# A change to a kernel

A Trainium2 kernel in raw Bass. Each change is traced through the code before it is run; then its result is given, and at the end why.

## The inputs

From the reference program:

~~~python
D_MODEL = 1024
BATCH = 1
SEQ = 256
DEPTH = 2
N_META = 16
NORM_EPS = 1e-6
RWKV_HEADS = 8
RWKV_HEAD_DIM = 64
RWKV_WIDTH = RWKV_HEADS * RWKV_HEAD_DIM
LORA_W = 64
LORA_A = 64
LORA_G = 128
RWKV_IN = 3 * RWKV_WIDTH + LORA_W + LORA_A + LORA_G
GN_EPS = 64e-5
LRU_BLOCKS = 8
LRU_BLOCK = 64
LRU_WIDTH = LRU_BLOCKS * LRU_BLOCK
CONV_WIDTH = 4
LRU_C = 8.0
EVEN_IN = RWKV_IN + 2 * LRU_WIDTH
EVEN_MIX = RWKV_WIDTH + LRU_WIDTH
GLA_HEADS = 4
GLA_DK = 128
GLA_DV = 256
GLA_KEY_WIDTH = GLA_HEADS * GLA_DK
GLA_VAL_WIDTH = GLA_HEADS * GLA_DV
GLA_LORA = 16
GLA_TAU = 16.0
GLA_CHUNK = 64
ODD_IN = 2 * GLA_KEY_WIDTH + 2 * GLA_VAL_WIDTH + GLA_LORA
N_GROUPS = 4
EXPERTS_PER_GROUP = 8
N_EXPERTS = N_GROUPS * EXPERTS_PER_GROUP
TOP_K = 2
EXPERT_FF = 256
N_EVEN = (DEPTH + 1) // 2
N_ODD = DEPTH // 2
kernel_name = 'hybrid_rwkv7_rglru_gla_hmoe'
~~~

The reference program's inputs, by name, type and shape:

~~~text
x: float32 [1, 256, 1024]
meta: float32 [16, 1024]
e_norm: float32 [1, 1024]
e_w_in: float32 [1, 1024, 2816]
e_mu: float32 [1, 1792]
e_decay0: float32 [1, 512]
e_decay_up: float32 [1, 64, 512]
e_iclr0: float32 [1, 512]
e_iclr_up: float32 [1, 64, 512]
e_gate_up: float32 [1, 128, 512]
e_k_k: float32 [1, 512]
e_k_a: float32 [1, 512]
e_r_k: float32 [1, 512]
e_ln_g: float32 [1, 512]
e_ln_b: float32 [1, 512]
e_conv_w: float32 [1, 4, 512]
e_conv_b: float32 [1, 512]
e_lru_wa: float32 [1, 8, 64, 64]
e_lru_ba: float32 [1, 512]
e_lru_wx: float32 [1, 8, 64, 64]
e_lru_bx: float32 [1, 512]
e_lru_lambda: float32 [1, 512]
e_w_out: float32 [1, 1024, 1024]
o_norm: float32 [1, 1024]
o_w_in: float32 [1, 1024, 3088]
o_g_up: float32 [1, 16, 512]
o_g_b: float32 [1, 512]
o_head_gain: float32 [1, 1024]
o_w_out: float32 [1, 1024, 1024]
m_norm: float32 [2, 1024]
m_w_group: float32 [2, 1024, 4]
m_b_group: float32 [2, 4]
m_w_router: float32 [2, 1024, 32]
m_b_router: float32 [2, 32]
m_w_gate: float32 [2, 32, 1024, 256]
m_w_up: float32 [2, 32, 1024, 256]
m_w_down: float32 [2, 32, 256, 1024]
final_norm: float32 [1024]
~~~

## The kernel

This version passes the check below. Parts that the changes do not touch are left out, as marked.

~~~python
from contextlib import ExitStack
import concourse.bass as bass
from concourse import mybir
ALU = mybir.AluOpType
ACT = mybir.ActivationFunctionType
AXX = mybir.AxisListType.X
F32 = mybir.dt.float32
BF16 = mybir.dt.bfloat16
I32 = mybir.dt.int32
U32 = mybir.dt.uint32
P = 128
D = 1024
KD = D // P
META = 16
SEQ = 256
T = META + SEQ
L = 64
NC = 5
TP = NC * L
PAD = TP - T
# ... lines 21 to 23 left out
O_IN = 3088
NE = 32
# ... lines 26 to 31 stand in the diff
TILES = [(META, P), (META + P, P), (0, META)]
PV = {}
# ... lines 34 to 38 left out
    _at += _rows
NPV = _at
# ... lines 41 to 47 stand in the diff
            return ctx.enter_context(nc.sbuf_tensor(name, shape, dt))
        def sem(name):
            return ctx.enter_context(nc.semaphore(name))
        ps = ctx.enter_context(nc.psum_tensor("ps", [P, 8, 512], F32))
        RA = sb("RA", [P, 12288])
        W = sb("W", [P, 21 * SLAB])
        U = sb("U", [P, 8192])
        hT = sb("hT", [P, KD, T])
        ident = sb("ident", [P, P])
# ... lines 57 to 59 left out
        before = sb("before", [P, P])
# ... lines 61 to 67 left out
        slam = sb("slam", [P, 8, 4])
        omka = sb("omka", [P, 4])
        epsb = sb("epsb", [P, 2])
# ... lines 71 to 78 stand in the diff
                n *= d
            v = W[:, first * SLAB:first * SLAB + n]
# ... lines 81 to 84 left out
        S = {}
        def s(name):
            if name not in S:
                S[name] = sem(name)
            return S[name]
# ... lines 90 to 98 left out
        X, XT, YY = (arr(i, NC, 4, L) for i in (3, 4, 5))
# ... lines 100 to 123 left out
        PT = arr(14, 3, 4, L)
# ... lines 125 to 129 left out
        sqG = arr(10, 8, T)
        elast = sb("elast", [P, 4, NC])
# ... lines 132 to 154 stand in the diff
        rsM = rt(T)
        LG = rt(3, NG + NE)
        BI = rt(NG + NE)
        gmax, gsum, v1, v2, w1, w2 = (rt(3) for _ in range(6))
        eg, ohg, sg4 = rt(3, NG), rt(3, NG), rt(3, NG)
# ... lines 160 to 177 stand in the diff
        @block.sync
        def _(sp):
            sp_passes = {-1: 0}
            for n, (t0, cnt) in enumerate(TILES):
                src = a["x"][0, t0 - META:t0 - META + cnt, :] if t0 else a["meta"]
                sp.dma_start(xtok[0:cnt, n, :], src).then_inc(s("ld_x"), 16)
            w_in = a["e_w_in"][0].rearrange("(p k) c -> p k c", k=KD)
            for g in range(11):
                if g >= 6:
                    sp.wait_ge(s("proj_done"), 2 * (g - 5))
                c0 = E_TILES[2 * g] * P
                sp.dma_start(wring[:, g % 6], w_in[:, :, c0:c0 + 2 * P]).then_inc(s(f"ld_w{g % 6}"), 16)
            sp.wait_ge(s("h_ready"), 5)
            sp.dma_start(wout, a["e_w_out"][0].rearrange("(k p) d -> p k d", p=P)).then_inc(s("ld_wout"), 16)
            def experts(y):
# ... lines 193 to 215 stand in the diff
            sp.wait_ge(s("pe_end"), 1)
            w_o = a["o_w_in"][0].rearrange("(p k) c -> p k c", k=KD)
            for g, (c0, w) in enumerate(O_GROUPS):
                if g >= 6:
                    sp.wait_ge(s("o_grp"), g - 5)
# ... lines 221 to 227 stand in the diff
            for n in range(2):
                sp.wait_ge(s("out_set"), n + 1)
                sp.dma_start(out[0, n * P:(n + 1) * P, :], yrow[:, n, 0, :]).then_inc(s("st_out"), 16)
            sp.wait_ge(s("st_out"), 32)
        @block.scalar
        def _(act):
            act_passes = {-1: 0}
            n_link = [0]
            def link(ins):
                n_link[0] += 1
                ins.then_inc(s("act_chain"), 1)
                act.wait_ge(s("act_chain"), n_link[0])
# ... lines 240 to 265 left out
            def evac(n):
                m = E_TILES[n]
                act.wait_ge(s("proj_done"), n + 1)
                src = ps[:, n % 4, 0:T]
                if 14 <= m < 18:
                    dst = xb[:, m - 14, 3:T + 3]
                elif m >= 18:
                    dst = gb[:, m - 18]
                else:
# ... lines 275 to 279 left out
                    dst = raw[:, i % 4, 1:T + 1]
# ... lines 281 to 339 left out
            for n in range(5 * NC):
                act.wait_ge(s("y_done"), n + 1)
                nc.scalar.activation(YY[:, n % NC], ps[:, 4 + n % 2, 0:256].rearrange("p (j v) -> p j v", j=4),
                                     ACT.Copy).then_inc(s("y_evac"), 1)
            for c in range(NC):
# ... lines 345 to 351 left out
                nc.scalar.activation(oT[:, :, c * L:(c + 1) * L], ps[:, 2, 0:256].rearrange("p (j v) -> p j v", j=4),
                                     ACT.Copy).then_inc(s("o_evac"), 1)
# ... lines 354 to 366 left out
            def experts(y):
                p0 = act_passes[y - 1]
# ... lines 369 to 371 left out
                act.dma_start(BI[:, 0:NG], a["m_b_group"][y:y + 1, :].broadcast_to([P, NG])).then_inc(s("ld_bi"), 16)
                act.dma_start(BI[:, NG:], a["m_b_router"][y:y + 1, :].broadcast_to([P, NE])).then_inc(s("ld_bi"), 16)
# ... lines 374 to 413 stand in the diff
            act.dma_start(gupO[:, :], a["o_g_up"][0]).then_inc(s("ld_gupO"), 16)
            norm(2, xnO, rsO, ("h_ready", 10))
            for n in range(29):
                act.wait_ge(s("oproj"), n + 1)
                b = ps[:, n % 4]
                if n == 0:
                    args = (gdT, b[0:16, 0:T], ACT.Copy)
                elif n < 5:
                    args = (qO[:, n - 1, PAD:TP], b[:, 0:T], ACT.Copy)
                elif n < 9:
                    args = (kO[:, n - 5, PAD:TP], b[:, 0:T], ACT.Copy)
                elif n < 21:
                    g, t = (n - 9) // 3, (n - 9) % 3
                    rows = 64 if t == 2 else P
                    args = (Vo[0:rows, t, g * 256:(g + 1) * 256], b[0:rows, 0:256], ACT.Copy)
                else:
                    args = (rr[:, n - 21], b[:, 0:T], ACT.Silu)
# ... lines 431 to 476 left out
        def _(pool):
            pool_passes = {-1: 0}
            n_link = [0]
            def link(ins):
                n_link[0] += 1
                ins.then_inc(s("pool_chain"), 1)
                pool.wait_ge(s("pool_chain"), n_link[0])
            def keep(dst, src, pattern, base, mult=1, op=ALU.is_ge):
                link(pool.affine_select(out=dst, in_=src, pattern=pattern, compare_op=op, fill=0.0, base=base,
                                        channel_multiplier=mult))
# ... lines 487 to 489 left out
            pool.sem_inc(s("consts"), 1)
# ... lines 491 to 500 left out
            for h in range(2):
                r = slice(64 * h, 64 * h + 64)
                for lev in range(6):
                    m = 1 << lev
                    nb = L // (2 * m)
                    dst = m_lev[r, lev, :].rearrange("p (b x r) -> p b x r", x=2, r=m)[:, :, 1, :]
                    one = ones[r, 0:nb * m].rearrange("p (b r) -> p b r", r=m)
                    keep(dst, one, [[-2 * m, nb], [0, m]], 0)
# ... lines 509 to 546 stand in the diff
        @block.tensor
        def _(pe):
# ... lines 549 to 559 left out
            pe.transpose(ps[:, 5, 0:NPV], pvr[0:NPV, :], ident[0:NPV, 0:NPV]).then_inc(s("pv_tr"), 1)
# ... lines 561 to 687 left out
            def out_proj(y):
                pe.wait_ge(s("ld_wout"), 16 * (y + 1))
                pe.wait_ge(s("mix_ready"), y + 1)
                for m in range(KD):
                    if m >= 4:
                        pe.wait_ge(s("res_add"), KD * y + m - 3)
# ... lines 694 to 701 left out
            def experts(y):
                p0 = pe_passes[y - 1]
# ... lines 704 to 722 left out
                for n, t in enumerate(terms):
                    for i, (lhs, rhs) in enumerate(t):
                        ins = pe.matmul(ps[:, 7, n * NE:(n + 1) * NE], lhs, rhs, start=(i == 0), stop=(i == len(t) - 1))
# ... lines 726 to 784 stand in the diff
                        pe.wait_ge(s("y_sum"), n + 1)
# ... lines 786 to 791 left out
                else:
                    pe.wait_ge(s("y_sum"), 4)
                    for n, (t0, cnt) in enumerate(TILES[:2]):
                        for k in range(KD):
# ... lines 796 to 801 stand in the diff
                return
# ... lines 803 to 806 left out
            for g, (c0, w) in enumerate(O_GROUPS):
# ... lines 808 to 817 left out
                for j, (rows, n, lhs, rhs) in enumerate(todo):
# ... lines 819 to 824 left out
                    if j == len(todo) - 1:
                        pe.wait_ge(s("oproj"), unit)
                        pe.sem_inc(s("o_grp"), 1)
# ... lines 828 to 883 left out
        def _(v):
            v_passes = {-1: 0}
            n_link = [0]
            def link(ins):
                n_link[0] += 1
                ins.then_inc(s("dve_chain"), 1)
                v.wait_ge(s("dve_chain"), n_link[0])
# ... lines 891 to 1039 left out
            for n in range(5 * NC):
# ... lines 1041 to 1047 left out
                tt(XT[:, c], XT[:, c], z[:, 1], ALU.subtract).then_inc(s("z_used"), 1)
                if lev < 5:
                    v.wait_ge(s("z_used"), n + 1)
                    v.sem_inc(s("x_set"), 1)
            v.wait_ge(s("pm_done"), NC)
            v.memset(ST, 0.0).then_inc(s("st_set"), 1)
            for c in range(NC):
# ... lines 1055 to 1058 left out
                tt(ST, STn, dlast[:, :, c:c + 1].to_broadcast([P, 4, L]), ALU.mult).then_inc(s("st_set"), 1)
# ... lines 1060 to 1066 left out
            for j in range(4):
                v.wait_ge(s("aux_evac"), 34 + j)
                link(v.reciprocal(root[:, j, 0:T], root[:, j, 0:T]))
                link(tt(oT[:, j, PAD:TP], oT[:, j, PAD:TP], root[:, j, 0:T], ALU.mult))
                link(v.tensor_scalar(oT[:, j, PAD:TP], oT[:, j, PAD:TP], col("ln_g", j), col("ln_b", j), ALU.mult, ALU.add))
# ... lines 1072 to 1083 stand in the diff
                for k in range(KD):
                    stt(out=dst[:, k], in0=hT[:, k], scalar=gains[:, gain, k:k + 1], in1=scratch,
                        op0=ALU.mult, op1=ALU.mult).then_inc(s("xn"), 1)
            def wide3(x, n):
# ... lines 1088 to 1101 stand in the diff
                for n, (_, cnt) in enumerate(TILES):
                    ins = tt(LG[0:cnt, n], ps[0:cnt, 6, n * 36:n * 36 + 36], BI[0:cnt], ALU.add)
                link(ins)
                link(v.tensor_reduce(gmax, LG[:, :, 0:NG], AXX, ALU.max))
                tt(eg, LG[:, :, 0:NG], wide3(gmax, NG), ALU.subtract).then_inc(s("route_in"), 1)
# ... lines 1107 to 1114 left out
                tt(w2, v2, v1, ALU.subtract).then_inc(s("route_in"), 1)
# ... lines 1116 to 1123 left out
                for o, oh in ((O1, oh1), (O2, oh2)):
                    for g in range(NG):
                        ins = tt(o[:, :, 8 * g:8 * g + 8], oh, ohg[:, :, g:g + 1].to_broadcast([P, 3, 8]), ALU.mult)
                link(ins)
                tt(AA, O1, O2, ALU.add).then_inc(s("A_set"), 1)
# ... lines 1129 to 1195 stand in the diff
                        continue
                    v.wait_ge(s(f"ld_y{n}"), 32 * (y + 1))
# ... lines 1198 to 1201 left out
            for i in range(5):
                v.wait_ge(s("h_tr"), i + 6)
                if i < 4:
                    t0 = TILES[i // 2][0]
                    k0 = 4 * (i % 2)
                    dst, src = hT[:, k0:k0 + 4, t0:t0 + P], ps[:, i, :].rearrange("p (k t) -> p k t", k=4)
                else:
                    dst, src = hT[:, :, 0:META], ps[:, 4, 0:P].rearrange("p (k t) -> p k t", k=8)
                tt(dst, dst, src, ALU.add).then_inc(s("h_ready"), 1)
# ... lines 1211 to 1220 left out
            v.sem_inc(s("opads"), 1)
# ... lines 1222 to 1226 left out
            v.tensor_tensor_scan(flat(CU), reset[:, :], flat(LA), 0.0, ALU.mult, ALU.add).then_inc(s("cu_set"), 1)
# ... lines 1228 to 1247 left out
            def pt_add(i):
                v.wait_ge(s("pt_done"), i + 1)
                mask = id64[:, :] if i == 0 else m_lev[:, 6 - i]
                for rows, sl, bk, n in ((slice(0, P), slice(0, 2), 2 * (i % 2), 8), (slice(0, 64), slice(2, 3), 2 * (i % 2) + 1, 4)):
                    dst = (PT if i == 0 else PTt)[rows, sl].rearrange("p s h t -> p (s h) t")
# ... lines 1253 to 1313 left out
def kernel(**inputs):
# ... lines 1315 to 1318 left out
    arrays, args = {}, {}
    for name in _INS:
        x = _np.ascontiguousarray(inputs[name])
# ... lines 1322 to 1329 stand in the diff
~~~

## The check

Each version is built for the chip and then run in the instruction-level simulator with its race detector on. The run must end, and the outputs must be finite and agree with the reference within bounds. A version can fail by a data race, a semaphore race, a deadlock, NaN or inf, wrong values, a read of memory that it has not written, or a refusal by the build. The simulator fills memory that was never written with NaN and refuses most reads of bytes that still belong to an earlier tile. The race detector takes semaphore waits and drains, with what follows from them, as order. Queue order serves between TensorE's matmuls and transposes, except in the row-tile case below; on another engine it does not order a compute instruction's write after an earlier compute instruction's read, whatever the distance. It also counts as data races, when nothing orders them, two engines on one PSUM bank and 32-partition quadrant, reads included; two matmuls from different row tiles of one tiling mode into one bank and quadrant; and two Pool instructions in which different Q7 cores both read or both write the same 16 partitions, the cores being counted from each operand's start partition. A wait on an engine's compute instruction covers its earlier compute instructions. Most reads of SBUF or PSUM bytes last written under another tensor's name are refused, padding included.

## Change 1, to the kernel above

~~~diff
--- before.py
+++ after.py
@@ -26,6 +26,7 @@
 NG = 4
 FF = 256
 NPAIR = NE // 2
+NIT = NPAIR // 2
 SLOTS = 64
 SLAB = 4 * TP
 FAR = 4096.0
@@ -41,7 +42,7 @@
 O_GROUPS = [(2048, 16), (0, 256), (256, 256), (512, 256), (768, 256)] + [(1024 + 256 * i, 256) for i in range(4)] \
     + [(2064 + 256 * i, 256) for i in range(4)]
 E_TILES = [14, 15, 16, 17, 18, 19, 20, 21, 12, 13, 4, 5, 6, 7, 0, 1, 2, 3, 8, 9, 10, 11]
-def program(nc, a, out, xn_dram, y_dram, upto=9):
+def program(nc, a, out, y_dram, upto=9):
     ctx = ExitStack()
     with ctx:
         def sb(name, shape, dt=F32):
@@ -71,8 +72,12 @@
         dlast = sb("dlast", [P, 4, NC])
         wr = sb("wr", [P, KD, NG + NE])
         np_i = sb("np_i", [P, 2], I32)
-        iota_i = sb("iota_i", [P, SLOTS], I32)
+        iota_b = sb("iota_b", [P, SLOTS], BF16)
+        rev = sb("rev", [P, 8])
+        lims = sb("lims", [P, 5])
         tok_i = sb("tok_i", [P, 3], I32)
+        tok_l = sb("tok_l", [P, 3], I32)
+        tokp = sb("tokp", [P, 2, 3])
         def arr(first, *dims):
             n = 1
             for d in dims:
@@ -132,23 +137,31 @@
         gupO = sb("gupO", [16, 4 * P])
         PLACE = {1: (0, 0), 2: (0, 1), 3: (1, 0), 4: (1, 1), 0: (2, 0)}
         slot_w = [RA[:, 0:12288].rearrange("p (e w) -> p e w", e=2), W[:, 0:12288].rearrange("p (e w) -> p e w", e=2)]
-        xrow = U[:, 0:3 * D].rearrange("p (t d) -> p t d", t=3)
-        yst = U[:, 0:2 * D].rearrange("p (s d) -> p s d", s=2)
-        xg = U[:, 3072:5120].rearrange("p (s d) -> p s d", s=2)
-        xgT = U[:, 5120:7168].rearrange("p (s k t) -> p s k t", s=2, k=KD)
-        sil, hid = U[:, 7168:7424], U[:, 7424:7680]
-        hidT = U[:, 7680:7936].rearrange("p (k t) -> p k t", k=2)
-        R = W[:, 12288:18432].rearrange("p (t e c) -> p t e c", t=3, e=NE)
+        xpart = U[:, 0:3072].bitcast(BF16).rearrange("p (t x d) -> p t x d", t=2, x=3)
+        xmeta = U[0:96, 3072:3584].bitcast(BF16)
+        xgT = U[:, 3584:5632].rearrange("p (k t) -> p k t", k=KD)
+        sil, hid = U[:, 5632:5888], U[:, 5888:6144]
+        hidT = U[:, 6144:6400].rearrange("p (k t) -> p k t", k=2)
+        Rb = U[:, 6400:6656].bitcast(BF16).rearrange("p (t c) -> p t c", t=2)
+        Rm = U[0:96, 6656:6784].bitcast(BF16)
+        tbs = U[:, 6784:6806].rearrange("p (b x) -> p b x", b=2)
+        sel = U[:, 6806:6814].rearrange("p (b x) -> p b x", b=2)
+        ix = U[:, 6816:6818]
+        inext, icur = (U[:, i:i + 2].bitcast(U32) for i in (6820, 6822))
+        wnext, wcur = U[:, 6824:6826], U[:, 6826:6828]
+        yst = W[:, 12288:14336].rearrange("p (s d) -> p s d", s=2)
+        rest = W[:, 14336:17408].rearrange("p (u d) -> p u d", u=6)
         yrow = W[:, 12288:18432].rearrange("p (t x d) -> p t x d", t=3, x=2)
         at = [18432]
         def rt(*dims, dt=F32):
             n = 1
             for d in dims:
                 n *= d
-            v = W[:, at[0]:at[0] + n]
-            at[0] += n
+            w = n if dt != BF16 else (n + 1) // 2
+            v = W[:, at[0]:at[0] + w]
+            at[0] += w
             if dt != F32:
-                v = v.bitcast(dt)
+                v = v.bitcast(dt)[:, 0:n]
             names = " ".join("abcd"[:len(dims)])
             return v.rearrange(f"p ({names}) -> p {names}", **{"abcd"[i]: d for i, d in enumerate(dims)}) \
                 if len(dims) > 1 else v
@@ -160,18 +173,9 @@
         pe4 = rt(3, NG, 8)
         el, oh1, oh2, s8 = (rt(3, 8) for _ in range(4))
         O1, O2, AA, WT, RM = (rt(3, NE) for _ in range(5))
-        cnt = rt(NE)
-        io = rt(SLOTS)
-        tokf = rt(3)
-        lims, cmp5 = rt(5), rt(5)
-        cmx = rt(1)
-        VV = rt(3, NPAIR, 6)
-        TB = rt(NPAIR, 6)
-        K2, WS, GI, SI = (rt(NPAIR) for _ in range(4))
-        GU, SU = rt(NPAIR, dt=U32), rt(NPAIR, dt=U32)
-        gc = [rt(1, dt=U32) for _ in range(2)]
-        sc = [rt(1, dt=U32) for _ in range(2)]
-        wc = [rt(1) for _ in range(2)]
+        RMx = rt(NE)
+        cmp5, cmx = rt(5), rt(1)
+        VV = rt(3, NPAIR, 12, dt=BF16)
         fnb = arr(0, D)
         fss = rt(2)
         assert at[0] <= 19 * SLAB
@@ -193,23 +197,27 @@
                 p0 = sp_passes[y - 1]
                 gate, up = (a[key][y].rearrange("e (p k) f -> p e (k f)", k=KD) for key in ("m_w_gate", "m_w_up"))
                 down = a["m_w_down"][y].rearrange("e (p k) d -> p e (k d)", k=2)
-                def pair(slot, i, uses):
-                    sp.wait_ge(s(f"wfree{slot}"), uses)
-                    sp.dma_start(slot_w[slot][:, :, 0:2048], gate[:, bass.ds(2 * i, 2), :]).then_inc(s(f"ld_gu{slot}"), 16)
-                    sp.dma_start(slot_w[slot][:, :, 2048:4096], up[:, bass.ds(2 * i, 2), :]).then_inc(s(f"ld_gu{slot}"), 16)
-                    sp.dma_start(slot_w[slot][:, :, 4096:6144], down[:, bass.ds(2 * i, 2), :]).then_inc(s(f"ld_d{slot}"), 16)
-                with sp.Fori(0, NPAIR // 2) as n:
+                def pair(slot, i, it):
+                    sp.wait_ge(s("gu_done"), 2 * it + slot + 1)
+                    sp.dma_start(slot_w[slot][:, :, 0:2048], gate[:, bass.ds(i, 2), :]).then_inc(s(f"ld_gu{slot}"), 16)
+                    sp.dma_start(slot_w[slot][:, :, 2048:4096], up[:, bass.ds(i, 2), :]).then_inc(s(f"ld_gu{slot}"), 16)
+                    sp.wait_ge(s("rows_done"), 2 * it + slot + 1)
+                    sp.dma_start(slot_w[slot][:, :, 4096:6144], down[:, bass.ds(i, 2), :]).then_inc(s(f"ld_d{slot}"), 16)
+                first = p0 * NIT
+                pair(0, 0, first)
+                sp.wait_ge(s("res_add"), KD * (y + 1))
+                pair(1, 2, first)
+                with sp.Fori(1, NIT) as n:
                     for slot in range(2):
-                        pair(slot, 2 * n + slot, n + p0 * (NPAIR // 2) + 1 + y)
+                        pair(slot, 4 * n + 2 * slot, n + first)
                 sp.wait_ge(s("npass"), y + 1)
                 passes = sp_passes[y] = sp.value_load(np_i[0:1, y:y + 1], min_val=1, max_val=5)
                 with sp.If(passes > 1):
                     with sp.Fori(1, passes) as q:
-                        with sp.Fori(0, NPAIR // 2) as n:
+                        with sp.Fori(0, NIT) as n:
                             for slot in range(2):
-                                pair(slot, 2 * n + slot, (q + p0) * (NPAIR // 2) + n + 1 + y)
+                                pair(slot, 4 * n + 2 * slot, (q + p0) * NIT + n)
             sp.wait_ge(s("proj_done"), 22)
-            sp.sem_inc(s("wfree0"), 1)
             experts(0)
             if upto < 2:
                 return
@@ -221,7 +229,6 @@
                 sp.dma_start(wring[:, g % 6, :, 0:w], w_o[:, :, c0:c0 + w]).then_inc(s(f"ld_w{g % 6}"), 16)
             sp.dma_start(wout, a["o_w_out"][0].rearrange("(k p) d -> p k d", p=P)).then_inc(s("ld_wout"), 16)
             sp.wait_ge(s("o_grp"), len(O_GROUPS))
-            sp.sem_inc(s("wfree0"), 1)
             experts(1)
             sp.wait_ge(s("pe_end"), 2)
             sp.dma_start(fnb, a["final_norm"].rearrange("(o d) -> o d", o=1).broadcast_to([P, D])).then_inc(s("ld_fn"), 16)
@@ -374,40 +381,60 @@
                 for n, (t0, cnt) in enumerate(TILES):
                     act.wait_ge(s("row_tr"), 3 * y + n + 1)
                     for hf in range(2):
-                        ins = nc.scalar.activation(xrow[0:cnt, n, hf * 512:(hf + 1) * 512], ps[0:cnt, 2 * n + hf, :], ACT.Copy)
-                    ins.then_inc(s("row_set"), 1)
-                    act.wait_ge(s("row_set"), 3 * y + n + 1)
-                    act.dma_start(xn_dram[t0:t0 + cnt, :], xrow[0:cnt, n, :]).then_inc(s("xn_st"), 16)
+                        src, c = ps[0:cnt, 2 * n + hf, :], slice(hf * 512, hf * 512 + 512)
+                        dst = xpart[:, n, 0, c] if n < 2 else xmeta[0:META, c]
+                        nc.scalar.activation(dst, src, ACT.Copy).then_inc(s("part1"), 1)
+                for n in range(3):
+                    for hf in range(2):
+                        act.wait_ge(s("rest1"), 6 * y + 2 * n + hf + 1)
+                        c = slice(hf * 512, hf * 512 + 512)
+                        dst = xpart[:, n, 1, c] if n < 2 else xmeta[32:32 + META, c]
+                        nc.scalar.activation(dst, rest[0:TILES[n][1], 2 * n + hf], ACT.Copy).then_inc(s("part2"), 1)
                 act.wait_ge(s("route_in"), 2 * y + 1)
                 nc.scalar.activation(eg, eg, ACT.Exp).then_inc(s("route_exp"), 1)
                 act.wait_ge(s("route_in"), 2 * y + 2)
                 nc.scalar.activation(w2, w2, ACT.Exp).then_inc(s("route_exp"), 1)
                 act.wait_ge(s("npass"), y + 1)
                 passes = act_passes[y] = act.value_load(np_i[0:1, y:y + 1], min_val=1, max_val=5)
-                act.wait_ge(s("xn_st"), 48 * (y + 1))
+                def gathered(it):
+                    act.wait_ge(s("g_done"), it + 1)
+                    for b in range(2):
+                        ins = nc.scalar.activation(xgT[:, 2 * b:2 * b + 2], ps[:, b, :].rearrange("p (k t) -> p k t", k=2),
+                                                   ACT.Copy)
+                    ins.then_inc(s("xga"), 1)
+                def tables(it):
+                    act.wait_ge(s("tb_done"), it + 1)
+                    nc.scalar.activation(tbs, ps[:, 5, 256:278].rearrange("p (b x) -> p b x", b=2), ACT.Copy) \
+                        .then_inc(s("tb_evac"), 1)
+                def step(it, more):
+                    for b in range(2):
+                        i = 2 * it + b
+                        act.wait_ge(s("gu_done"), i + 3)
+                        nc.scalar.activation(sil, ps[:, 4, 0:FF], ACT.Silu).then_inc(s("sil"), 1)
+                        if b == 1 and more:
+                            gathered(it + 1)
+                        if b == 0 and more:
+                            tables(it + 1)
+                        act.wait_ge(s("ht_done"), i + 1)
+                        nc.scalar.activation(hidT, ps[:, 5, 0:FF].rearrange("p (k t) -> p k t", k=2),
+                                             ACT.Copy).then_inc(s("hte"), 1)
+                        act.wait_ge(s("rows_done"), i + 3)
+                        act.wait_ge(s("idx_set"), i + 1)
+                        act.wait_ge(s(f"y_free{b}"), it + 1)
+                        nc.scalar.activation(yst[:, b, 0:512], ps[:, 6, :], ACT.Copy, scale=wcur[:, b:b + 1]) \
+                            .then_inc(s("ya"), 1)
                 with act.Fori(0, passes) as q:
-                    with act.Fori(0, NPAIR // 2) as n:
-                        for b in range(2):
-                            use = (q + p0) * (NPAIR // 2) + n
-                            i = 2 * use + b
-                            act.wait_ge(s("xt_done"), i + 1)
-                            nc.scalar.activation(xgT[:, b, 0:4], ps[:, 0, :].rearrange("p (k t) -> p k t", k=4),
-                                                 ACT.Copy).then_inc(s("xta"), 1)
-                            act.wait_ge(s("gu_done"), i + 1)
-                            nc.scalar.activation(sil, ps[:, 2, 0:FF], ACT.Silu).then_inc(s("sil"), 1)
-                            act.wait_ge(s("ht_done"), i + 1)
-                            nc.scalar.activation(hidT, ps[:, 3, 0:FF].rearrange("p (k t) -> p k t", k=2),
-                                                 ACT.Copy).then_inc(s("hte"), 1)
-                            act.wait_ge(s("rows_done"), i + 1)
-                            act.wait_ge(s(f"idx_set{b}"), use + 1)
-                            act.wait_ge(s(f"y_st{b}"), use * 16)
-                            nc.scalar.activation(yst[:, b, 0:512], ps[:, 4, :], ACT.Copy, scale=wc[b]) \
-                                .then_inc(s(f"ya{b}"), 1)
+                    tables((q + p0) * NIT)
+                    gathered((q + p0) * NIT)
+                    with act.Fori(0, NIT - 1) as n:
+                        step((q + p0) * NIT + n, True)
+                    step((q + p0) * NIT + NIT - 1, False)
                 act.wait_ge(s("scat"), y + 1)
                 for n, (t0, cnt) in enumerate(TILES):
                     for x in range(2):
                         act.dma_start(yrow[0:cnt, n, x, :], y_dram[x * T + t0:x * T + t0 + cnt, :]) \
                             .then_inc(s(f"ld_y{n}"), 16)
+            act.sem_inc(s("ya"), 1)
             experts(0)
             if upto < 2:
                 return
@@ -509,38 +536,34 @@
                     keep(dst, dst, [[2 * m, nb], [0, m]], m - 1, mult=-1)
                 dst = m_lev1n[r, :].rearrange("p (b x) -> p b x", x=2)[:, :, 0]
                 keep(dst, ones[r, 0:32], [[-2, 32]], -1, op=ALU.is_equal)
-            pool.iota(iota_i[:, :], [[1, SLOTS]], base=0, channel_multiplier=0)
+            for b in range(2):
+                pool.sem_inc(s(f"y_free{b}"), 1)
+            pool.iota(iota_b[:, :], [[1, SLOTS]], base=0, channel_multiplier=0, allow_small_or_imprecise_dtypes=True)
+            for i in range(8):
+                pool.memset(rev[:, i:i + 1], float(8 - i))
+            for i in range(5):
+                pool.memset(lims[:, i:i + 1], float(SLOTS * i))
             for n, (t0, _) in enumerate(TILES):
                 link(pool.iota(tok_i[:, n:n + 1], [[1, 1]], base=t0, channel_multiplier=1))
             pool.sem_inc(s("consts"), 1)
             def experts(y):
                 p0 = pool_passes[y - 1]
-                pool.wait_ge(s("res_add"), KD * (y + 1))
-                link(pool.memset(xg[:, :, :], 0.0))
                 pool.wait_ge(s("npass"), y + 1)
                 passes = pool_passes[y] = pool.value_load(np_i[0:1, y:y + 1], min_val=1, max_val=5)
-                pool.wait_ge(s("xn_st"), 48 * (y + 1))
-                last_row, last_out = pool.to_reg(T - 1), pool.to_reg(2 * T - 1)
+                last_out = pool.to_reg(2 * T - 1)
                 with pool.Fori(0, passes) as q:
-                    with pool.Fori(0, NPAIR // 2) as n:
-                        use = (q + p0) * (NPAIR // 2) + n
+                    with pool.Fori(0, NIT) as n:
+                        it = (q + p0) * NIT + n
                         for b in range(2):
-                            pool.wait_ge(s(f"idx_set{b}"), use + 1)
-                            pool.wait_ge(s("xt_done"), 2 * use)
+                            pool.wait_ge(s("ya"), 2 * it + b + 2)
+                            pool.wait_ge(s("yd"), 2 * it + b + 2)
                             pool.sem_inc(s("pool_go"), 1)
-                            pool.indirect_dma_start(out=xg[:, b, :], out_offset=None, in_=xn_dram,
-                                                    in_offset=bass.IndirectOffsetOnAxis(ap=gc[b], axis=0),
-                                                    bounds_check=last_row, oob_is_err=False).then_inc(s(f"xg_ld{b}"), 16)
-                        for b in range(2):
-                            pool.wait_ge(s(f"ya{b}"), use + 1)
-                            pool.wait_ge(s(f"yd{b}"), use + 1)
-                            pool.sem_inc(s("pool_go"), 1)
-                            pool.indirect_dma_start(out=y_dram, out_offset=bass.IndirectOffsetOnAxis(ap=sc[b], axis=0),
+                            pool.indirect_dma_start(out=y_dram, out_offset=bass.IndirectOffsetOnAxis(ap=icur[:, b:b + 1], axis=0),
                                                     in_=yst[:, b, :], in_offset=None,
                                                     bounds_check=last_out, oob_is_err=False).then_inc(s(f"y_st{b}"), 16)
-                for b in range(2):
-                    pool.wait_ge(s(f"y_st{b}"), (passes + p0) * (16 * NPAIR // 2))
-                pool.nop()
+                        for b in range(2):
+                            pool.wait_ge(s(f"y_st{b}"), it * 16 + 16)
+                            pool.sem_inc(s(f"y_free{b}"), 1)
                 pool.sem_inc(s("scat"), 1)
             for y in range(2 if upto >= 2 else 1):
                 experts(y)
@@ -726,59 +749,68 @@
                 ins.then_inc(s("rk_done"), 1)
                 pe.wait_ge(s("npass"), y + 1)
                 passes = pe_passes[y] = pe.value_load(np_i[0:1, y:y + 1], min_val=1, max_val=5)
-                pe.wait_ge(s("row_set"), 3 * y + 3)
-                with pe.Fori(0, passes) as q:
-                    pe.wait_ge(s("R_set"), q + p0 + 1)
-                    for i in range(NPAIR):
-                        for n, (_, cnt) in enumerate(TILES):
-                            ins = pe.matmul(ps[:, 6, i * 6:i * 6 + 6], R[0:cnt, n, 2 * i:2 * i + 2, :].rearrange(
-                                "p e c -> p (e c)"), VV[0:cnt, n, i, :], start=(n == 0), stop=(n == 2))
-                    ins.then_inc(s("tb_done"), 1)
-                    with pe.Fori(0, NPAIR // 2) as n:
+                pe.wait_ge(s("part2"), 6 * y + 6)
+                pe.wait_ge(s("part3"), 6 * y + 6)
+                def gather(it, n, ks):
+                    for k in ks:
+                        o = ps[:, k // 2, (k % 2) * 256:(k % 2) * 256 + 256]
+                        c = slice(k * P, (k + 1) * P)
+                        for t in range(2):
+                            for x in range(3):
+                                pe.matmul(o, xpart[:, t, x, c], Rb[:, t], start=(t == 0 and x == 0), stop=False)
+                        ins = pe.matmul(o, xmeta[:, c], Rm, start=False, stop=True)
+                    if ks[-1] == KD - 1:
+                        ins.then_inc(s("g_done"), 1)
+                    else:
                         for b in range(2):
-                            use = (q + p0) * (NPAIR // 2) + n
-                            i = 2 * use + b
-                            w = slot_w[b]
-                            pe.wait_ge(s(f"xg_ld{b}"), use * 16 + 16)
-                            pe.wait_ge(s("xta"), i)
-                            pe.wait_ge(s("xtd"), i)
-                            for k in range(KD):
-                                ins = pe.transpose(ps[:, k // 4, (k % 4) * P:(k % 4) * P + P],
-                                                   xg[:, b, k * P:(k + 1) * P], ident[:, :])
-                            ins.then_inc(s("xt_done"), 1)
-                            pe.wait_ge(s("xta"), i + 1)
-                            pe.wait_ge(s("xtd"), i + 1)
-                            pe.wait_ge(s(f"ld_gu{b}"), use * 32 + 32)
-                            pe.wait_ge(s("hid"), i)
-                            for k in range(KD):
+                            for t, cnt in ((0, P), (1, P), (2, META)):
+                                lhs = Rb[:, t, b * P:(b + 1) * P] if t < 2 else Rm[0:META, b * P:(b + 1) * P]
+                                ins = pe.matmul(ps[:, 5, 256 + 11 * b:267 + 11 * b], lhs, VV[0:cnt, t, bass.ds(2 * n + b, 1), 0:11]
+                                                .rearrange("p a x -> p (a x)"), start=(t == 0), stop=(t == 2))
+                        ins.then_inc(s("tb_done"), 1)
+                def step(it, n, more):
+                    for b in range(2):
+                        i = 2 * it + b
+                        w = slot_w[b]
+                        if b == 0:
+                            pe.wait_ge(s("xga"), it + 1)
+                            pe.wait_ge(s("xgd"), it + 1)
+                        pe.wait_ge(s(f"ld_gu{b}"), it * 32 + 32)
+                        for k in range(KD):
+                            for e in range(2):
+                                r = slice(64 * e, 64 * e + 64)
+                                gu = w[:, e, 0:4096].rearrange("p (x k f) -> p x k f", x=2, k=KD)
+                                ins = pe.matmul(ps[r, 4, :], xgT[:, k, b * P + 64 * e:b * P + 64 * e + 64], gu[:, :, k, :],
+                                                start=(k == 0), stop=(k == KD - 1))
+                        ins.then_inc(s("gu_done"), 1)
+                        if more:
+                            if b == 0:
+                                pe.wait_ge(s("R_set"), it + 2)
+                            gather(it + 1, n + 1, range(4 * b, 4 * b + 4))
+                        pe.wait_ge(s("hid"), i + 1)
+                        if more and b == 0:
+                            pe.wait_ge(s("tb_evac"), it + 2)
+                        for k in range(2):
+                            ins = pe.transpose(ps[:, 5, k * P:(k + 1) * P], hid[:, k::2], ident[:, :])
+                        ins.then_inc(s("ht_done"), 1)
+                        pe.wait_ge(s("hte"), i + 1)
+                        pe.wait_ge(s(f"ld_d{b}"), it * 16 + 16)
+                        pe.wait_ge(s("ya"), i + 1)
+                        pe.wait_ge(s("yd"), i + 1)
+                        for hf in range(2):
+                            for k in range(2):
                                 for e in range(2):
                                     r = slice(64 * e, 64 * e + 64)
-                                    gu = w[:, e, 0:4096].rearrange("p (x k f) -> p x k f", x=2, k=KD)
-                                    ins = pe.matmul(ps[r, 2, :], xgT[:, b, k, r], gu[:, :, k, :],
-                                                    start=(k == 0), stop=(k == KD - 1))
-                            ins.then_inc(s("gu_done"), 1)
-                            pe.wait_ge(s("hid"), i + 1)
-                            pe.wait_ge(s("hte"), i)
-                            for k in range(2):
-                                ins = pe.transpose(ps[:, 3, k * P:(k + 1) * P], hid[:, k::2], ident[:, :])
-                            ins.then_inc(s("ht_done"), 1)
-                            pe.wait_ge(s("hte"), i + 1)
-                            pe.wait_ge(s(f"ld_d{b}"), use * 16 + 16)
-                            if b == 0:
-                                pe.wait_ge(s("ya1"), use)
-                                pe.wait_ge(s("yd1"), use)
-                            else:
-                                pe.wait_ge(s("ya0"), use + 1)
-                                pe.wait_ge(s("yd0"), use + 1)
-                            for hf in range(2):
-                                for k in range(2):
-                                    for e in range(2):
-                                        r = slice(64 * e, 64 * e + 64)
-                                        dn = w[:, e, 4096 + k * D + hf * 512:4096 + k * D + hf * 512 + 512]
-                                        ins = pe.matmul(ps[r, 4 + hf, :], hidT[:, k, r], dn, start=(k == 0), stop=(k == 1))
-                            ins.then_inc(s("rows_done"), 1)
-                            pe.wait_ge(s("rows_done"), i + 1)
-                            pe.sem_inc(s(f"wfree{b}"), 1)
+                                    dn = w[:, e, 4096 + k * D + hf * 512:4096 + k * D + hf * 512 + 512]
+                                    ins = pe.matmul(ps[r, 6 + hf, :], hidT[:, k, r], dn, start=(k == 0), stop=(k == 1))
+                        ins.then_inc(s("rows_done"), 1)
+                with pe.Fori(0, passes) as q:
+                    pe.wait_ge(s("R_set"), (q + p0) * NIT + 1)
+                    gather((q + p0) * NIT, 0, range(0, 4))
+                    gather((q + p0) * NIT, 0, range(4, 8))
+                    with pe.Fori(0, NIT - 1) as n:
+                        step((q + p0) * NIT + n, n, True)
+                    step((q + p0) * NIT + NIT - 1, NIT - 1, False)
                 pe.sem_inc(s("pe_end"), 1)
                 if y == 0:
                     for n, (t0, cnt) in enumerate(TILES):
@@ -796,6 +828,8 @@
                             ins = pe.transpose(ps[:, 2 * n + k // 4, (k % 4) * P:(k % 4) * P + P],
                                                hT[:, k, t0:t0 + P], ident[:, :])
                         ins.then_inc(s("hr_done"), 1)
+            pe.sem_inc(s("gu_done"), 2)
+            pe.sem_inc(s("rows_done"), 2)
             out_proj(0)
             experts(0)
             if upto < 2:
@@ -1072,12 +1106,16 @@
                 link(tt(oT[:, j, PAD:TP], oT[:, j, PAD:TP], BV[:, j, PAD:TP], ALU.add))
                 ins = tt(mixT[:, j], oT[:, j, PAD:TP], GT[:, j, PAD:TP], ALU.mult)
             ins.then_inc(s("mix_ready"), 1)
+            link(v.tensor_scalar(tok_l[:, :], tok_i[:, :], 15, None, ALU.bitwise_and))
+            link(v.tensor_copy(tokp[:, 0], tok_i[:, :]))
+            link(v.tensor_copy(tokp[:, 1], tok_l[:, :]))
+            link(tt(tokp[:, 0], tokp[:, 0], tokp[:, 1], ALU.subtract))
+            v.sem_inc(s("yd"), 1)
             def res_add(y):
                 for m in range(KD):
                     v.wait_ge(s("res_done"), KD * y + m + 1)
                     tt(hT[:, m], hT[:, m], ps[:, m % 4, 0:T], ALU.add).then_inc(s("res_add"), 1)
                 v.wait_ge(s("res_add"), KD * (y + 1))
-                v.sem_inc(s("wfree1"), 1)
             def norm(i, gain, scratch, dst):
                 v.wait_ge(s("nrs"), i)
                 link(v.reciprocal(scratch, scratch))
@@ -1088,14 +1126,19 @@
                 return x.unsqueeze(2).to_broadcast([P, 3, n])
             def first_max(dst, src, top, n, tmp):
                 link(tt(tmp, src, wide3(top, n), ALU.is_equal))
-                for i in range(n):
-                    ins = v.tensor_scalar(tmp[:, :, i], tmp[:, :, i], float(n - i), None, ALU.mult)
-                link(ins)
+                link(tt(tmp, tmp, rev[:, 8 - n:].unsqueeze(1).to_broadcast([P, 3, n]), ALU.mult))
                 link(v.tensor_reduce(gsum, tmp, AXX, ALU.max))
                 link(tt(dst, tmp, wide3(gsum, n), ALU.is_equal))
             def experts(y):
                 p0 = v_passes[y - 1]
                 norm(2 * y + 1, 2 + y, rsM, xnE)
+                link(v.memset(xmeta, 0.0))
+                for n, (_, cnt) in enumerate(TILES):
+                    for hf in range(2):
+                        v.wait_ge(s("part1"), 6 * y + 2 * n + hf + 1)
+                        c = slice(hf * 512, hf * 512 + 512)
+                        one = xpart[:, n, 0, c] if n < 2 else xmeta[0:META, c]
+                        tt(rest[0:cnt, 2 * n + hf], ps[0:cnt, 2 * n + hf, :], one, ALU.subtract).then_inc(s("rest1"), 1)
                 v.wait_ge(s("lg_done"), y + 1)
                 v.wait_ge(s("ld_bi"), 32 * (y + 1))
                 link(v.memset(LG, 0.0))
@@ -1129,67 +1172,102 @@
                 link(tt(WT, O1, wide3(w1, NE), ALU.mult))
                 link(tt(pe4.rearrange("p t g e -> p t (g e)"), O2, wide3(w2, NE), ALU.mult))
                 link(tt(WT, WT, pe4.rearrange("p t g e -> p t (g e)"), ALU.add))
-                v.tensor_copy(io, iota_i[:, :])
-                v.tensor_copy(tokf, tok_i[:, :])
-                for i in range(5):
-                    ins = v.memset(lims[:, i:i + 1], float(SLOTS * i))
-                link(ins)
-                v.tensor_copy(VV[:, :, :, 0], wide3(tokf, NPAIR))
-                v.memset(VV[:, :, :, 1], 1.0)
-                v.tensor_copy(VV[:, :, :, 2:4], O2.rearrange("p t (i x) -> p t i x", x=2))
-                link(v.tensor_copy(VV[:, :, :, 4:6], WT.rearrange("p t (i x) -> p t i x", x=2)))
+                for n, (_, cnt) in enumerate(TILES):
+                    for hf in range(2):
+                        v.wait_ge(s("part2"), 6 * y + 2 * n + hf + 1)
+                        c = slice(hf * 512, hf * 512 + 512)
+                        two = xpart[:, n, 1, c] if n < 2 else xmeta[32:32 + META, c]
+                        three = xpart[:, n, 2, c] if n < 2 else xmeta[64:64 + META, c]
+                        tt(three, rest[0:cnt, 2 * n + hf], two, ALU.subtract).then_inc(s("part3"), 1)
+                pw = pe4.rearrange("p t g e -> p t (g e)")
+                cols = VV.rearrange("p t i x -> p (t i) x")
+                wt = WT.rearrange("p t (i x) -> p (t i) x", x=2)
+                w4 = pw.rearrange("p t (i x) -> p (t i) x", x=2)
+                o2 = O2.rearrange("p t (i x) -> p (t i) x", x=2)
+                for n in range(3):
+                    v.tensor_scalar(VV[:, n, :, 0], O2[:, n, 0:NPAIR], 0.0, tokp[:, 0, n:n + 1], ALU.mult, ALU.add)
+                    v.tensor_scalar(VV[:, n, :, 1], O2[:, n, 0:NPAIR], 0.0, tokp[:, 1, n:n + 1], ALU.mult, ALU.add)
+                v.memset(VV[:, :, :, 2], 1.0)
+                for x in range(2):
+                    v.tensor_copy(cols[:, :, 3 + 4 * x], o2[:, :, x])
+                    link(v.tensor_copy(cols[:, :, 4 + 4 * x], wt[:, :, x]))
+                    link(tt(w4[:, :, x], wt[:, :, x], cols[:, :, 4 + 4 * x], ALU.subtract))
+                    link(v.tensor_copy(cols[:, :, 5 + 4 * x], w4[:, :, x]))
+                    link(tt(cols[:, :, 6 + 4 * x], w4[:, :, x], cols[:, :, 5 + 4 * x], ALU.subtract))
                 v.wait_ge(s("rk_done"), y + 1)
                 link(v.tensor_reduce(cmx, ps[:, 7, 96:128], AXX, ALU.max))
                 link(stt(out=RM, in0=ps[:, 7, 0:96].rearrange("p (t e) -> p t e", t=3), scalar=1.0, in1=AA,
                          op0=ALU.add, op1=ALU.mult))
                 link(v.tensor_scalar(RM, RM, -1.0, None, ALU.add))
-                link(v.tensor_scalar(cmp5, lims, cmx, None, ALU.is_lt))
+                link(v.memset(RMx, -1.0))
+                for x in range(3):
+                    ins = v.tensor_copy(RMx[32 * x:32 * x + META], RM[0:META, 2])
+                link(ins)
+                link(v.tensor_scalar(cmp5, lims[:, :], cmx, None, ALU.is_lt))
                 link(v.tensor_reduce(cmx, cmp5, AXX, ALU.add))
                 v.tensor_copy(np_i[:, y:y + 1], cmx).then_inc(s("npass"), 1)
                 v.wait_ge(s("npass"), y + 1)
                 passes = v_passes[y] = v.value_load(np_i[0:1, y:y + 1], min_val=1, max_val=5)
-                with v.Fori(0, passes) as q:
-                    for n in range(3):
-                        ins = tt(R[:, n], io.unsqueeze(1).to_broadcast([P, NE, SLOTS]),
-                                 RM[:, n].unsqueeze(2).to_broadcast([P, NE, SLOTS]), ALU.is_equal)
-                    ins.then_inc(s("R_set"), 1)
-                    v.wait_ge(s("tb_done"), q + p0 + 1)
-                    v.tensor_scalar(RM, RM, float(-SLOTS), None, ALU.add).then_inc(s("tbl"), 1)
-                    v.tensor_copy(TB.rearrange("p i x -> p (i x)"), ps[:, 6, 0:6 * NPAIR]).then_inc(s("tbl"), 1)
-                    v.wait_ge(s("tbl"), (q + p0) * 6 + 2)
+                def onehot(n):
+                    for t in range(2):
+                        tt(Rb[:, t].rearrange("p (e c) -> p e c", e=4), iota_b[:, :].unsqueeze(1).to_broadcast([P, 4, SLOTS]),
+                           RM[:, t, bass.ds(4 * n, 4)].unsqueeze(2).to_broadcast([P, 4, SLOTS]), ALU.is_equal)
+                    tt(Rm.rearrange("p (e c) -> p e c", e=4), iota_b[0:96, :].unsqueeze(1).to_broadcast([96, 4, SLOTS]),
+                       RMx[0:96, bass.ds(4 * n, 4)].unsqueeze(2).to_broadcast([96, 4, SLOTS]), ALU.is_equal) \
+                        .then_inc(s("R_set"), 1)
+                def gathered(it):
+                    v.wait_ge(s("g_done"), it + 1)
+                    for b in range(2):
+                        ins = v.tensor_copy(xgT[:, 4 + 2 * b:6 + 2 * b], ps[:, 2 + b, :].rearrange("p (k t) -> p k t", k=2))
+                    ins.then_inc(s("xgd"), 1)
+                def tables(it):
+                    v.wait_ge(s("tb_evac"), it + 1)
                     for h in range(2):
                         r = slice(64 * h, 64 * h + 64)
-                        v.tensor_copy(K2[r], TB[r, :, 2 + h])
-                        v.tensor_copy(WS[r], TB[r, :, 4 + h])
-                    stt(out=GI, in0=TB[:, :, 1], scalar=-FAR, in1=TB[:, :, 0], op0=ALU.mult, op1=ALU.add) \
-                        .then_inc(s("tbl"), 1)
-                    v.wait_ge(s("tbl"), (q + p0) * 6 + 3)
-                    v.tensor_scalar(GI, GI, FAR, None, ALU.add).then_inc(s("tbl"), 1)
-                    v.wait_ge(s("tbl"), (q + p0) * 6 + 4)
-                    v.tensor_copy(GU, GI)
-                    stt(out=SI, in0=K2, scalar=float(T), in1=GI, op0=ALU.mult, op1=ALU.add).then_inc(s("tbl"), 1)
-                    v.wait_ge(s("tbl"), (q + p0) * 6 + 5)
-                    v.tensor_copy(SU, SI).then_inc(s("tbl"), 1)
-                    with v.Fori(0, NPAIR // 2) as n:
-                        use = (q + p0) * (NPAIR // 2) + n
-                        for b in range(2):
-                            v.wait_ge(s("tbl"), (q + p0) * 6 + 6)
-                            v.wait_ge(s(f"xg_ld{b}"), use * 16)
-                            v.wait_ge(s(f"y_st{b}"), use * 16)
-                            v.tensor_copy(gc[b], GU[:, bass.ds(2 * n + b, 1)])
-                            v.tensor_copy(sc[b], SU[:, bass.ds(2 * n + b, 1)])
-                            v.tensor_copy(wc[b], WS[:, bass.ds(2 * n + b, 1)]).then_inc(s(f"idx_set{b}"), 1)
-                        for b in range(2):
-                            i = 2 * use + b
-                            v.wait_ge(s("xt_done"), i + 1)
-                            v.tensor_copy(xgT[:, b, 4:8], ps[:, 1, :].rearrange("p (k t) -> p k t", k=4)) \
-                                .then_inc(s("xtd"), 1)
-                            v.wait_ge(s("sil"), i + 1)
-                            tt(hid, sil, ps[:, 2, FF:2 * FF], ALU.mult).then_inc(s("hid"), 1)
-                            v.wait_ge(s("rows_done"), i + 1)
-                            v.wait_ge(s(f"idx_set{b}"), use + 1)
-                            v.tensor_scalar(yst[:, b, 512:1024], ps[:, 5, :], wc[b], None, ALU.mult) \
-                                .then_inc(s(f"yd{b}"), 1)
+                        v.tensor_copy(sel[r], tbs[r, :, 3 + 4 * h:7 + 4 * h])
+                    tt(ix, tbs[:, :, 0], tbs[:, :, 1], ALU.add).then_inc(s("tbl"), 1)
+                    v.wait_ge(s("tbl"), it * 6 + 1)
+                    stt(out=ix, in0=tbs[:, :, 2], scalar=-FAR, in1=ix, op0=ALU.mult, op1=ALU.add).then_inc(s("tbl"), 1)
+                    v.wait_ge(s("tbl"), it * 6 + 2)
+                    stt(out=ix, in0=sel[:, :, 0], scalar=float(T), in1=ix, op0=ALU.mult, op1=ALU.add).then_inc(s("tbl"), 1)
+                    v.tensor_reduce(wnext, sel[:, :, 1:4], AXX, ALU.add)
+                    v.wait_ge(s("tbl"), it * 6 + 3)
+                    v.tensor_scalar(ix, ix, FAR, None, ALU.add).then_inc(s("tbl"), 1)
+                    v.wait_ge(s("tbl"), it * 6 + 4)
+                    v.tensor_copy(inext, ix).then_inc(s("tbl"), 1)
+                def step(it, n, more):
+                    if more:
+                        v.wait_ge(s("g_done"), it + 1)
+                        onehot(n + 1)
+                    for b in range(2):
+                        v.wait_ge(s(f"y_free{b}"), it + 1)
+                        if b == 0:
+                            v.wait_ge(s("tbl"), it * 6 + 5)
+                        v.tensor_copy(icur[:, b:b + 1], inext[:, b:b + 1])
+                        v.tensor_copy(wcur[:, b:b + 1], wnext[:, b:b + 1]).then_inc(s("idx_set"), 1)
+                    v.wait_ge(s("idx_set"), 2 * it + 2)
+                    v.tensor_copy(ix, ix).then_inc(s("tbl"), 1)
+                    for b in range(2):
+                        i = 2 * it + b
+                        v.wait_ge(s("sil"), i + 1)
+                        tt(hid, sil, ps[:, 4, FF:2 * FF], ALU.mult).then_inc(s("hid"), 1)
+                        if b == 1 and more:
+                            gathered(it + 1)
+                        if b == 0 and more:
+                            v.wait_ge(s("tbl"), it * 6 + 6)
+                            tables(it + 1)
+                        v.wait_ge(s("rows_done"), i + 3)
+                        v.tensor_scalar(yst[:, b, 512:1024], ps[:, 7, :], wcur[:, b:b + 1], None, ALU.mult) \
+                            .then_inc(s("yd"), 1)
+                with v.Fori(0, passes) as q:
+                    onehot(0)
+                    tables((q + p0) * NIT)
+                    gathered((q + p0) * NIT)
+                    with v.Fori(0, NIT - 1) as n:
+                        step((q + p0) * NIT + n, n, True)
+                    step((q + p0) * NIT + NIT - 1, NIT - 1, False)
+                    link(v.tensor_scalar(RM, RM, float(-SLOTS), None, ALU.add))
+                    link(v.tensor_scalar(RMx, RMx, float(-SLOTS), None, ALU.add))
                 for n, (t0, cnt) in enumerate(TILES):
                     if y == 1 and n == 2:
                         v.wait_ge(s(f"ld_y{n}"), 32 * (y + 1))
@@ -1322,8 +1400,7 @@
         arrays[f"in_{name}_dram"] = x
         args[name] = nc.dram_tensor(f"in_{name}_dram", x.shape, mybir.dt.from_np(x.dtype), kind="ExternalInput").ap()
     out = nc.dram_tensor("out_0_dram", (1, SEQ, D), F32, kind="ExternalOutput").ap()
-    xn_rows = nc.dram_tensor("xn_rows", (T, D), F32).ap()
     y_rows = nc.dram_tensor("y_rows", (2 * T, D), F32).ap()
-    program(nc, args, out, xn_rows, y_rows)
+    program(nc, args, out, y_rows)
     r = _run(nc, [arrays], core_ids=[0])
     return r.results[0]["out_0_dram"]
~~~

### Trace

1. Hunks in order.
   - `NIT = 8`; `xn_dram` goes.
   - New tensors: `iota_b`, `rev`, `lims`, `tok_l`, `tokp`.
   - U is recarved: `xpart`, `xmeta`, `xgT`, `sil`, `hid`, `hidT`, `Rb`, `Rm`, `tbs`, `sel`, `ix`, `inext`, `icur`, `wnext`, `wcur`. W gets `yst` and `rest` at 12288 and 14336. `rt` handles BF16, and the `rt` list changes.
   - SP: `pair` waits `gu_done` and `rows_done` in place of `wfree`.
   - ACT: `part1`, `part2`, `xga`, `tb_evac`, and new step functions.
   - Pool: constants, `y_free0/1`, scatter only.
   - PE: gather by one-hot matmul into banks 0-3, tables in bank 5, gate/up in bank 4, rows in banks 6-7.
   - DVE: `tokp`, `rev`, memset of `xmeta`, `rest1`, `part3`, `VV`, `RMx`, and the new loop.
   - Caller: `xn_rows` goes.

2. Layout. `xpart` is 3072 words, or 6144 bf16 = 2·3·1024. `xmeta` is 512 words = 1024 bf16. `xgT` is 2048 words = 8·256. `Rb` is 256 words = 2·256 bf16, and `Rm` is 128 words = 256 bf16. `tbs` 6784:6806 is 2·11, and `sel` 6806:6814 is 2·4. `ix`, `inext`, `icur`, `wnext` and `wcur` end at 6828, below 8192. No two overlap. In W, `yst` ends at 14336, `rest` at 17408, and `rt` starts at 18432. `yrow` covers `yst`, but its DMAs wait for `scat`, which Pool raises after the last `y_st`.

3. Weight slots. Do the SP waits protect a slot still being read? PE adds 2 to `gu_done` and `rows_done` first. At n=1, slot 0 needs `gu_done` 3, which is item 0. Slot 1 needs 4, item 1. At n=7, slot 0 needs 15 = 2+13, which is item 12, its previous user. `rows_done` counts alike. For y=1 the index begins at `p0*NIT`, and the offset of 2 is added only once, so the counts go on. The first `pair(1, ...)` also waits `res_add`. Closed.

4. Constants. `rev` and `lims` are Pool memsets before the linked iotas. The wait on `pool_chain` covers them before `consts`. `tokp[:,0]` holds multiples of 16 up to 256 and `tokp[:,1]` holds 0 to 15, so both are exact in bf16. `rev[:, 8-n:]` gives n..1, as `n - i` did.

5. Row splitting at y=0. The DVE order is `norm(...)`, whose eight last instructions each add 1 to `xn`, then `link(v.memset(xmeta, 0.0))`, then `v.wait_ge(s("part1"), 1)`. The memset writes `U[0:96, 3072:3584]`. ACT runs all six `part1` copies in one loop. For n=2 it waits only `row_tr` 3 and then writes `xmeta[0:META, c]` twice, which are partitions 0-15 of the same bytes. Is the memset ordered before those copies?

6. Signals that could carry the order. The memset raises only `dve_chain`, which is awaited on DVE. An `xn` increment belongs to an instruction in front of the memset, and a wait on it covers earlier instructions, not later ones. The next new DVE signal is `rest1`. ACT first awaits `rest1` in its second loop, after all six `part1` copies.

7. Could PE pass it on? The wait before the row transposes is in lines left out, but those lines are unchanged. In the old code DVE went straight from `norm` to `lg_done`, and its following signals are `route_in`, `A_set` and `npass`. If the third `row_tr` needed one of these, DVE would be stuck. It waits `part1` 5 and 6 before it reaches them, and `part1` 5 needs `row_tr` 3. So no wait in the unchanged lines can hold `row_tr` 3 behind the memset in a program that proceeds.

8. Could ACT itself have awaited it? ACT's wait lines before this loop in `experts` are left out too, but the same argument holds. Between `norm` and `part1` DVE raises nothing except the memset's own chain count. The transposes fill banks 0-5 by `2 * n + hf`, each once, so PE needs no release from DVE through `rest1` either. The DVE wait on `part1` runs from ACT to DVE and stands after the memset, so it gives no order in the needed direction. The two writes are unordered. The Trainium skill's architecture page says that engines run in parallel and are ordered only by semaphores. If the memset lands late, it also zeroes rows 0-15 of the first bf16 part.

9. Correction of scope: the writes to `xmeta[32:48]` and `xmeta[64:80]` are not in doubt. ACT's second part waits `rest1`, whose instruction follows the linked memset. DVE's third part follows the same link. Only the first part, on partitions 0-15, is exposed.

10. PSUM in the split. ACT reads bank 0, then DVE reads bank 0 after `part1` 1 while ACT is on bank 1. DVE trails by a whole bank. Closed by `v.wait_ge(s("part1"), 6 * y + 2 * n + hf + 1)`.

11. Main loop. With it=0, b=0, PE does gate/up, then `R_set` 2, then gather k=0..3 into banks 0-1. `xga` 1 and `xgd` 1 were awaited, so these banks are read out. The tables go to bank 5 columns 256:278, after the last `hte`. The transposes into bank 5 wait `tb_evac` 2, so ACT's read does not meet them. The accumulation groups sharing a bank are issued complete, one after another, so clearing the bits harms none. ACT's write of `xgT` for the next trip waits `g_done`, which follows the b=1 gate/up reads.

12. Index chain. `tbl` rises by 6 per trip: sum, FAR term, T term, offset, `inext`, then the `ix` copy. `tables(it+1)` waits `it*6+6`. `icur` and `wcur` are replaced after `y_free` at it+1. Pool raises that after the scatter, itself issued after `ya` and `yd`. With it=0 the scatter for b=0 needs 2, the seed plus item 0. At b=0 the row matmuls need `ya` 1, the seed. No cycle appears. At the last trip `more` is false on all three engines, and `R_set`, `g_done` and `tb_done` each end a pass 8 higher.

13. Weighing. Layout, counts, banks and indices close. The zeroing of `xmeta` against ACT's first-part copy for the 16 meta rows is unordered on every schedule, and it is met in layer 0 before the expert loop starts. The forecast is a data race on SBUF between DVE's memset and the ACT copies. Wrong values are only a possible consequence.

Verdict before the run: it fails with a data race (chance of passing: 7 in 100).

### Result

The version failed with a data race.

~~~text
RaceCondition: Single-core race (core 0)
WRITE(U) without proper synchronization with prior op WRITE(U) which is DVE instruction #293, but this WRITE is only synchronized with DVE instructions through #292.
Prior Instruction I-5200 : DVE Memset out=[dt.uint32@U_set+3072:[[8192, 96], [1, 512]]] mode=Const constant=0  update:S[dve_chain]++1
Current Instruction I-656 : ACT Activation wait:S[row_tr]>=3 out=[dt.bfloat16@U_set+6144:[[16384, 16], [1, 512]]] in=[dt.float32@ps_set+2048:[[4096, 16], [1, 512]], 0, 1, 0] func=ActivationFunctionType.Copy  update:S[part1]++1
~~~

## Trying a fix

Steps 5 to 8 found it: I-5200 is `link(v.memset(xmeta, 0.0))`, DVE #293, and I-656 is the ACT `part1` copy into `xmeta`, synchronized through #292 only. A repair must place the memset before the `xn` increments that lead to `row_tr` 3.

~~~diff
--- before.py
+++ after.py
@@ -1132,6 +1132,6 @@
             def experts(y):
                 p0 = v_passes[y - 1]
+                link(v.memset(xmeta, 0.0))
                 norm(2 * y + 1, 2 + y, rsM, xnE)
-                link(v.memset(xmeta, 0.0))
                 for n, (_, cnt) in enumerate(TILES):
                     for hf in range(2):
~~~

The memset now precedes the `xn` instructions, the last of which is likely the #292 that already reaches ACT through `row_tr`. No semaphore count changes. The risk is an earlier user of U[0:96, 3072:3584], but the former Pool memset of `xg` covered those bytes with only `res_add` awaited. A greater risk is a second race that the first hid, such as `rest` in W over bytes whose owner stands in left-out lines. Chance of passing: 76 in 100.

The patched version passed the check.

The run confirms that placing the memset before `norm` orders it, with no signal added, and that the feared race on `rest` did not show; the patched version was not run on a chip. The patch cures the fault and gives up no part of the change. The text before the run says that a repair must place the memset before the `xn` increments; that is too strict, since an ACT wait, ahead of its copies into `xmeta`, on a signal raised by the memset or by a later DVE instruction would also order the two writes. Its path to ACT still leans on the left-out waits between `xn` and `row_tr`. The two `link` calls at the end of the pass loop remain to be mended.

## Why change 1 failed

The deciding rule is that a wait on a compute instruction covers that instruction and its engine's earlier compute instructions, never later ones. It comes from the check's description.

Before the change nothing here needed the order. The `xrow` copies filled U[0:3072], which no memset touched. The zeroed bytes belonged to `xg`, and Pool both awaited that memset and issued the gathers into it.

On a chip the hazard is real: the Trainium skill's architecture page says engines run in parallel and unsynchronised access to one memory is a hazard. A late memset would zero the first bf16 part of the 16 meta rows. The memset is queued right behind `norm`, so it would usually finish first (not run).

The trace in hindsight. Steps 5 to 8 decided it, and the message confirms the pair. Steps 7 and 8 reasoned around left-out PE and ACT waits; the message's "only synchronized with DVE instructions through #292" settles that doubt.

Step 13 is false in "Layout, counts, banks and indices close". In the failing code, and still in the patched version, `link(v.tensor_scalar(RM, ...))` and its `RMx` twin stand inside `with v.Fori(0, passes)`, while `n_link` advances only as the program is built. Each pass after the first adds 2 to `dve_chain` without raising any awaited constant, so later link waits can be met early. With one pass the counts agree. Step 12 recounted `R_set`, `g_done` and `tb_done` but never this chain. Step 11 is false in "issued complete, one after another" for banks 4, 6 and 7: there the loop over `e` stands inside the loop over `k`, so the groups of `e` = 0 and `e` = 1 alternate in one bank. They do no harm for another reason: `r` puts them on partitions 0-63 and 64-127, and the bits are cleared only in the 32-partition quadrants that a matmul writes. The check's pass does not clear these lines for inputs that take a second pass.

To carry over. When a buffer is zeroed on one engine and then partly filled by another, check that the filler waits, directly or through another engine's signal, on one raised by the zeroing instruction, by a later compute instruction on that engine, or by any later instruction of that engine once it has itself waited for the zeroing or drained; a signal raised just before the zeroing gives no order.
